# A change to a kernel

A Trainium2 kernel in raw Bass. Each change is traced through the code before it is run; then its result is given, and at the end why.

## The inputs

From the reference program:

~~~python
D_MODEL = 1024
BATCH = 1
SEQ = 512
DEPTH = 2
GRID_W = 64
CTX_LEN = 256
N_MIXERS = 2
N_FNET_LAYERS = (DEPTH + 1) // 2
N_RWKV_LAYERS = DEPTH // 2
N_VRES_LAYERS = N_RWKV_LAYERS - 1
FNET_GROUPS = 4
FNET_GROUP_DIM = D_MODEL // FNET_GROUPS
HEAD_SIZE = 64
N_HEADS = D_MODEL // HEAD_SIZE
D_DECAY_LORA = 64
D_AAA_LORA = 64
D_MV_LORA = 32
D_GATE_LORA = 128
N_DIRS = 2
N_EXPERTS = 16
D_EXPERT = 1024
CAPACITY_FACTOR = 2
NORM_EPS = 1e-6
LNX_EPS = 64e-5
HEAD_DIM = 64
N_GROUP_HEADS = 4
GROUP_WIDTH = N_GROUP_HEADS * HEAD_DIM
MIX_WIDTH = 4 * GROUP_WIDTH
MLA_Q_RANK = 256
MLA_KV_RANK = 128
MLA_NOPE = 64
MLA_ROPE = 32
MLA_V = 64
SWA_KV_HEADS = 2
SWA_WINDOW = 128
IDX_HEADS = 8
IDX_DIM = 32
DSA_TOPK = 256
FOX_HEADS = 4
D_FF = 4 * D_MODEL
ROPE_THETA = 10000.0
Q_BLOCK = 128
EPS = 1e-6
IN_WIDTH = sum(IN_SPLITS)
_drawn_inputs = setup_inputs
def setup_inputs(seed=0):
    out = dict(first_inputs(seed))
    for name, value in second_inputs(seed + 1).items():
        if name != "x":
            out[name + "_2"] = value
    return out
def setup_inputs(seed=0):
    import zlib
    import numpy as np
    out = dict(_drawn_inputs(seed))
    spreads = {}
    factors = {'ada_b': 3.033,
     'fnet_bo': 7.535,
     'rw_w1': 3.38,
     'rw_w2': 3.361,
     'rw_lnx_b': 8.0,
     'mla_q_norm_2': 8.0,
     'mla_kv_norm_2': 5.794,
     'swa_sinks_2': 8.0,
     'fox_b_f_2': 3.88}
    for name, (base, spread) in spreads.items():
        noise = np.random.default_rng([zlib.crc32(name.encode()), seed]).standard_normal(out[name].shape)
        drawn = base * np.exp(spread * noise) if base else spread * noise
        out[name] = __import__('jax').numpy.asarray(drawn.astype(out[name].dtype))
    for name, factor in factors.items():
        out[name] = (out[name] * factor).astype(out[name].dtype)
    return out
~~~

## The kernel

This version passes the check below. Parts that the changes do not touch are left out, as marked.

~~~python
import concourse.bass as bass
from concourse import mybir
from contextlib import ExitStack, contextmanager
import math
import numpy as np
D = 1024
KT = D // 128
NX, NC = 512, 256
NE = 16
CAPX, CAPC = 2 * NX // NE, 2 * NC // NE
FILL = CAPX + CAPC
HALF = 512
RING = 3
ADA_SLABS, FNET_SLABS, EXPERT_SLABS, RWKV_SLABS, LAYER_SLABS = 24, 3, 6, 9, 24
SLABS = ADA_SLABS + FNET_SLABS + 2 * NE * EXPERT_SLABS + RWKV_SLABS + 2 * LAYER_SLABS
WORK = 24 * 1024 + 256 + NX
CH, GC = 64, 4
NCH, NCX = (NX + NC) // CH, NX // CH
HEADS = 4
# ... lines 20 to 47 left out
for _name, _w in [("C", 2 * 129), ("S", 2 * 128), ("cx", 2 * 257), ("cc", 129), ("sx", 2 * 255), ("sc", 127), ("alt", 386), ("w128", 1024)]:
    FN[_name] = (_n, _n + _w)
    _n += _w
assert _n <= 4096
# ... lines 52 to 58 stand in the diff
for _d in range(2):
    _a = 1 - _d
    _z = [("z", _a, _j) for _j in range(1, 12)]
    RK_PE += [("x0", _d, _b) for _b in range(3)]
# ... lines 63 to 66 left out
    for _l in range(1, 6):
        RK_PE += [("T", _d, _l, _b) for _b in range(3)]
        for _b in range(3):
            RK_PE += [("XX", _d, _l, _b)] + [_z.pop(0) for _ in range(min(1, len(_z)))]
# ... lines 71 to 127 left out
AT_PE, AT_DVE, AT_ACT = [], [], []
# ... lines 129 to 157 left out
AT_BANK, AT_FREE = {}, {}
# ... lines 159 to 174 left out
        self.order, self.last = order, 0
    def next(self, *name):
        at = place_in(self.order, name)
        n, self.last = at - self.last, at
        assert n > 0, name
        return n
# ... lines 181 to 185 left out
        n, self.last = len(self.order) - self.last, 0
# ... lines 187 to 191 left out
    def at(self, more=0):
# ... lines 193 to 207 left out
EX_BANK = {
# ... lines 209 to 229 left out
class Side:
# ... lines 231 to 235 left out
    def add(self, name):
        self.t[name].n += 1
        return 1
    def next(self, name):
        self.t[name].n += 1
        return self.t[name].at()
    def first_bank(self):
        self.bank = 0
        return self.t["filled"].at()
# ... lines 245 to 248 left out
    def next_bank(self):
        self.bank += 1
        return self.K.banks[(self.bank - 1) % self.width]
    def source(self):
        return "more" if self.doubled and (self.t["slab"].n + self.t["more"].n) % (2 * RING) >= RING else "slab"
    def slot(self):
        name = self.source()
        return self.t[name].n % RING + (RING if name == "more" else 0)
    def landed(self):
        turn = self.t[self.source()]
        v = 16 * (turn.n // RING + 1)
        for i, per in turn.loops:
            v = i * (16 * per // RING) + v
        return v
    def next_slab(self):
        at = self.slot()
        self.t[self.source()].n += 1
        return self.K.ring[at]
    @contextmanager
    def loop(self, name, turns):
        first = {k: t.n for k, t in self.t.items()}
        with self.eng.Fori(0, turns) as i:
            for k, t in self.t.items():
                t.loops.append((i, PER.get(name, {}).get(k, 0)))
            yield i
            for k, t in self.t.items():
                t.loops.pop()
                got = t.n - first[k]
                if got and got != PER.get(name, {}).get(k, 0):
                    self.K.wrong.add((name, k, got))
                if got:
                    t.n = first[k] + PER.get(name, {}).get(k, 0) * turns
def build(nc, slabs_d, vecs_d, tabs1_d, tabs2_d, aux_d, lora_d, x_d, ctx_d, out_d, kv_d):
# ... lines 282 to 286 left out
    with stack:
        def sb(name, shape):
            return stack.enter_context(nc.sbuf_tensor(name, shape, f32))
        def sem(name):
            return stack.enter_context(nc.semaphore(name))
        ring = [sb(f"ring{s}", [128, KT, HALF]) for s in range(RING)]
        resx, resc = sb("resx", [128, KT, NX]), sb("resc", [128, KT, NC])
        hx, hc = sb("hx", [128, KT, NX]), sb("hc", [128, KT, NC])
# ... lines 295 to 298 left out
        work = sb("work", [128, WORK])
        P = [stack.enter_context(nc.psum_tensor(f"bank{i}", [128, 512], f32)) for i in range(8)]
        slab_loaded = [sem(f"slab_loaded{s}") for s in range(2 * RING)]
        at_pe, at_dve, at_act, pe_steps = (sem(n) for n in ("at_pe", "at_dve", "at_act", "pe_steps"))
        rk_pe, rk_dve, rk_act, rk_pool = (sem(n) for n in ("rk_pe", "rk_dve", "rk_act", "rk_pool"))
        kv_staged, kv_stored, k_loaded, v_loaded, g_loaded = (sem(n) for n in ("kv_staged", "kv_stored", "k_loaded", "v_loaded", "g_loaded"))
# ... lines 305 to 310 stand in the diff
        asked, answered, tables_loaded, aux_loaded, stored = (sem(n) for n in ("asked", "answered", "tables_loaded", "aux_loaded", "stored"))
        class K:
            wrong = set()
            banks = P
# ... lines 315 to 318 left out
        def cut(whole, at, *shape):
            n = math.prod(shape)
            v = whole[:, at:at + n]
            if len(shape) == 2:
                v = v.rearrange("p (a b) -> p a b", a=shape[0])
            if len(shape) == 3:
                v = v.rearrange("p (a b c) -> p a b c", a=shape[0], b=shape[1])
            return v
# ... lines 327 to 370 left out
        left, o = cut(work, o, 768), o + 768
        slot, o = cut(work, o, 768), o + 768
# ... lines 373 to 384 left out
        index = stack.enter_context(nc.sbuf_tensor("index", [128, 2], mybir.dt.uint32))
# ... lines 386 to 445 left out
        hxf, hcf, rcf = flat(hx), flat(hc), flat(resc)
# ... lines 447 to 466 left out
        o2 = o
# ... lines 468 to 473 left out
        KN, o = cut(work, o, 2, NX), o + 2 * NX
        VA, o = cut(work, o, 4, 256), o + 4 * 256
        S, o = cut(work, o, HEADS, NX), o + HEADS * NX
# ... lines 477 to 483 stand in the diff
        o = TAB1["chunk"][0]
        ranks = [None]
        for i in range(1, NX // 128):
# ... lines 487 to 489 left out
        assert o <= NTAB1, o
        cumk = rcf.rearrange("p (h n) -> p h n", h=HEADS)
        o = 1536
        aux = hcf[:, 0:o]
        pv, o = cut(hcf, o, 27), o + 32
        lf, o = cut(hcf, o, 4, HEADS), o + 16
        le, o = cut(hcf, o, 4, HEADS), o + 16
# ... lines 497 to 499 left out
        lows, sums, esink = ([cut(hcf, o + at + HEADS * j, HEADS) for j in range(2)] for at in (0, 8, 16))
        rstd2 = PT[:, 0, :]
# ... lines 502 to 505 left out
        TURN = {"cqi0": (Fm, 10, 32, None), "cqi1": (Fm, 11, 32, None), "cki": (Fm, 17, 32, None), "akr": (Fm, 16, 32, None),
# ... lines 507 to 518 left out
        def at_done(engine, l, *name):
            order, count = {"pe": (AT_PE, at_pe), "dve": (AT_DVE, at_dve), "act": (AT_ACT, at_act)}[engine]
# ... lines 521 to 525 left out
        def ex_count(order, l, i, name, first=0):
# ... lines 527 to 545 left out
        CHUNKED = "p (c n) -> p c n"
# ... lines 547 to 553 left out
        def _(sp):
# ... lines 555 to 567 left out
            def experts(l, first, apart):
                ahead = RING if l == 0 else 2 * RING
                others = {1: ("act", "g0"), 3: ("dve", "hid0"), 5: ("act", "g1"), 7: ("dve", "hid1"), 10: ("dve", "ys0"), 11: ("dve", "ys1")}
                def pair(i, last=False):
                    by_pe = 0
                    for q in range(12):
                        if q in others:
                            engine, step = others[q]
# ... lines 576 to 636 left out
        def _(pe):
            me = Side(pe, K)
            t = me.t
            def mm(out, lhsT, rhs, k, n):
                return pe.matmul(out, lhsT, rhs, start=(k == 0), stop=(k == n - 1))
            def square_sum(k, parts):
                pe.wait_ge(norm_act, me.next("na"))
                for sq, b, n in parts:
                    m = mm(b[:, 0:n], ones, sq[:, k, 0:n], k, KT)
                if k == KT - 1:
                    m.then_inc(norm_pe, me.add("np"))
            def scaled(k):
                pe.wait_ge(norm_dve, me.t["nd"].at(k + 1 - KT))
# ... lines 650 to 658 left out
            def dense(segs, first=None, then=None):
                pe.wait_ge(slab_loaded[me.slot()], me.landed())
                w = me.next_slab()
                for j in range(4):
                    for h, n in segs:
                        if me.reuses():
                            pe.wait_ge(drained, me.reused())
                        b = me.next_bank()
                        for k in range(KT):
                            if first and j == 0:
                                first(k)
                            m = mm(b[:, 0:n], w[:, k, j * 128:(j + 1) * 128], h[:, k, :], k, KT)
                        m.then_inc(filled, me.add("filled"))
                    if then:
                        then(j)
                pe.drain().then_inc(slab_used, 1)
# ... lines 675 to 776 left out
            def moe(l, ctx):
# ... lines 778 to 826 left out
                with me.loop("expert_ctx" if ctx else "expert", NE // 2) as i:
                    def bank(name):
                        b, engine, step, before = EX_BANK[ctx][name]
# ... lines 830 to 860 left out
                    def turned(h):
# ... lines 862 to 983 left out
            def banks(p, *name, after=()):
# ... lines 985 to 987 left out
                for engine in ("dve", "act", "pool"):
                    order = {"dve": RK_DVE, "act": RK_ACT, "pool": RK_POOL}[engine]
                    last = max(((-step[1], place_in(order, step[2:])) for step in list(after) + freed if step[0] == engine), default=None)
# ... lines 991 to 1101 left out
            with me.loop("pair", KT) as p:
# ... lines 1103 to 1135 left out
                assert rk.rest() == 0
# ... lines 1137 to 1140 left out
            head_sums(KT, "mean", Y, "dve", ("yf", 1))
            head_sums(KT, "var", sqs, "act", ("sq",))
            gate_product(KT)
            pe.wait_ge(*rk_done("dve", KT, "res"))
# ... lines 1145 to 1153 stand in the diff
            def at_ready(l, *name, after=()):
                for engine, order in (("dve", AT_DVE), ("act", AT_ACT)):
                    last = max((place_in(order, step[1:]) for step in list(after) + AT_FREE.get(name, []) if step[0] == engine), default=0)
                    if last:
                        pe.wait_ge(*at_done(engine, l, *order[last - 1]))
                pe.sem_inc(pe_steps)
                return P[AT_BANK[name]] if name in AT_BANK else None
            def at_slab():
                pe.wait_ge(slab_loaded[me.slot()], me.landed())
                return me.next_slab()
            with me.loop("layer", 2) as l:
# ... lines 1165 to 1174 left out
                def rotated(name):
                    out = at_ready(l, "rot", name, after=[("dve", "u", name)])
                    mm(out[:, :], tab2(f"rot{TURN[name][2]}"), sines[TURNED.index(name) % 3], 0, 1).then_inc(at_pe, ak.one("rot", name))
                def index_scores(i, half):
                    n = 128 * (i + 1)
                    for h in range(4 * half, 4 * half + 4):
                        out = at_ready(l, "ix", i, h, after=[("dve", "r", "cki")])
                        rows = slice(32 * (h % 4), 32 * (h % 4) + 32)
                        mm(out[:, 0:n], Fm[rows, 10 + h // 4, 128 * i:128 * i + 128], Fm[rows, 17, 0:n], 0, 1).then_inc(at_pe, ak.one("ix", i, h))
# ... lines 1184 to 1216 left out
                def turned(u, h):
# ... lines 1218 to 1288 left out
                pe.drain().then_inc(slab_used, 1)
# ... lines 1290 to 1304 left out
                pe.drain().then_inc(slab_used, 1)
# ... lines 1306 to 1312 left out
                pe.drain().then_inc(slab_used, 1)
# ... lines 1314 to 1320 left out
                pe.drain().then_inc(slab_used, 1)
# ... lines 1322 to 1324 left out
                for u in range(len(ATTENTION)):
# ... lines 1326 to 1333 left out
                    turned(u, 2)
                    times_values(u, 1)
                    turned(u, 3)
# ... lines 1337 to 1341 left out
                assert ak.rest() == 0
                pe.wait_ge(*at_done("act", l, "ot", len(ATTENTION) - 1))
                me.first_bank()
                dense_summed([(OT, NX)], [(sq2, P[0], NX)])
# ... lines 1346 to 1384 stand in the diff
                for b, n in parts:
                    act.activation(root[:, at:at + n], b[:, 0:n], ACT.Ln, bias=tiny, scale=1.0 / D)
                    at += n
                act.drain()
                act.activation(root[:, 0:at], root[:, 0:at], ACT.Exp, scale=-0.5).then_inc(norm_act, me.add("na"))
            def shifts(segs, l, which):
                for k in range(KT):
                    act.wait_ge(norm_dve, me.next("nd"))
                    for h, j in segs:
                        m = act.activation(h[:, k, :], h[:, k, :], ACT.Identity, bias=mod[:, l, 3 * which, k, j:j + 1])
                    m.then_inc(norm_act, me.add("na"))
            both = [(resx, sqx), (resc, sqc)]
            act.wait_ge(tables_loaded, 64)
            act.wait_ge(fed, 1)
            act.activation(cs[:, :, 0:2], vec("c").rearrange("p (k j) -> p k j", j=2), ACT.Silu)
            act.drain().then_inc(answered, me.add("answered"))
            tile_squares([(resx, sqx0), (resc, sqc0)], wait=False)
            root(rstd, [(P[6], NX), (P[7], NC)])
            act.wait_ge(norm_pool, 2)
            act.wait_ge(asked, me.next("asked"))
            for k in range(KT):
                act.activation(hx[:, k, 0:256], hx[:, k, 0:256], ACT.Identity, bias=mod[:, 0, 0, k, 0:1], scale=ghalf[:, k, 0:1])
                act.activation(hx[:, k, 257:512], hx[:, k, 257:512], ACT.Copy, scale=ghalf[:, k, 0:1]).then_inc(norm_act, me.add("na"))
# ... lines 1408 to 1411 left out
            act.drain().then_inc(answered, me.add("answered"))
# ... lines 1413 to 1415 left out
            def moe(l, ctx):
                tiles = 6 if ctx else 4
                act.wait_ge(asked, me.next("asked"))
                act.activation(aff[:, 0:tiles, :], aff[:, 0:tiles, :], ACT.Exp)
                act.drain().then_inc(answered, me.add("answered"))
                for j in range(2 * tiles):
                    tt, half = divmod(j, 2)
                    act.wait_ge(tok_filled, 12 * l + j + 1)
                    act.activation(htok[:, tt, 512 * half:512 * half + 512], P[1 + j % 6][:, :], ACT.Copy).then_inc(tok_drained, 1)
                def row_numbers(b, n):
                    act.wait_ge(index_summed, n)
                    act.activation(index[0:2 * CAPC, 1:2], b[0:2 * CAPC, 257:258], ACT.Copy)
                    act.activation(index[:, 0:1], b[:, 256:257], ACT.Copy).then_inc(index_ready, 1)
# ... lines 1429 to 1433 left out
                with me.loop("expert_ctx" if ctx else "expert", NE // 2) as i:
# ... lines 1435 to 1440 left out
                    def turned(h):
# ... lines 1442 to 1447 left out
                        act.activation(hidTx[:, 4 * h:4 * h + 4, :], ex_bank(l, f"T{h}x")[:, :].rearrange("p (q n) -> p q n", q=4),
                                       ACT.Copy).then_inc(ex_drained_act, 1)
# ... lines 1450 to 1458 left out
            for b, at, n, what in LORA:
                dst, func = {"w": (HW, ACT.Tanh), "a": (HA, ACT.Copy), "g": (HG, ACT.Sigmoid)}[what]
# ... lines 1461 to 1463 left out
            for what, half in WIDE:
                for b, m4, at, n in wide(what, half):
                    f = 4 * half + m4
                    dst = Rx[:, 1 + f, :] if what == "r" else {"k": Kst, "v": Vst}[what][:, f, at:at + n]
# ... lines 1468 to 1541 left out
            with me.loop("pair", KT) as p:
# ... lines 1543 to 1575 left out
                assert rk.rest() == 0
# ... lines 1577 to 1580 left out
            tile_squares([(resx, sqx3)])
            root(rstd, [(P[0], NX)])
            shifts([(hx, 0)], 1, 1)
            moe(1, False)
            act.wait_ge(asked, me.next("asked"))
            act.dma_start(tabs2, tabs2_d).then_inc(tables_loaded, 16)
            tile_squares([(resx, sq2)])
# ... lines 1588 to 1594 stand in the diff
                ak = Steps(AT_ACT)
                def copied(dst, src, *name, scale=1.0):
                    act.wait_ge(*at_done("pe", l, *name))
                    act.activation(dst, src, ACT.Copy, scale=scale).then_inc(at_act, ak.one(*name))
                def token_rows(dst, name, j, n):
                    copied(dst[:, 2 * j:2 * j + 2], at_bank(name, j)[:, 0:2 * n].rearrange("p (a n) -> p a n", a=2), name, j)
                def squared(name):
                    f = PLAIN[name]
                    act.wait_ge(*at_done("pe", l, "x", name))
                    act.activation(Fm[:, f, :], at_bank("x", name)[:, :], ACT.Copy)
                    act.activation(S[:, f, :], at_bank("x", name)[:, :], ACT.Square).then_inc(at_act, ak.one("x", name))
# ... lines 1606 to 1623 left out
                def weights_back(u, h):
# ... lines 1625 to 1628 left out
                    act.activation(copied_to, at_bank("T", u, h)[:, 0:n], ACT.Copy).then_inc(at_act, ak.one("pt", u, h))
                def rows_back(u):
# ... lines 1631 to 1633 left out
                    act.activation(OT[:, j:j + 2, 128 * i:128 * i + 128], at_bank("OT", u)[:, 0:256].rearrange("p (a n) -> p a n", a=2),
                                   ACT.Copy).then_inc(at_act, ak.one("ot", u))
# ... lines 1636 to 1650 left out
                act.activation(S[:, 0:2, :], S[:, 0:2, :], ACT.Exp, scale=-0.5).then_inc(at_act, ak.one("root"))
# ... lines 1652 to 1682 left out
                    if more:
                        exponentials(u + 1, (2, 3))
                rows_back(len(ATTENTION) - 1)
                assert ak.rest() == 0
# ... lines 1687 to 1694 stand in the diff
            act.wait_ge(stored, 16 * KT)
        @block.vector
        def _(v):
            me = Side(v, K)
# ... lines 1699 to 1701 left out
            def tt(out, a, b, op):
                v.tensor_tensor(out, a, b, op)
            def ts(out, a, s1, op0, s2=None, op1=None):
                if op1 is None:
                    v.tensor_scalar(out, a, s1, None, op0)
                else:
                    v.tensor_scalar(out, a, s1, s2, op0, op1)
# ... lines 1709 to 1712 left out
            def rooted():
                me.t["na"].n += KT + 1
                v.wait_ge(norm_act, me.t["na"].at())
            def scaled(segs, root, gain):
                for k in range(KT):
                    at = 0
                    for res, h, n, j in segs:
                        m = v.scalar_tensor_tensor(h[:, k, :], res[:, k, :], gain(k, j), root[:, at:at + n], ALU.mult, ALU.mult)
                        at += n
                    m.then_inc(norm_dve, me.add("nd"))
# ... lines 1723 to 1726 left out
            v.drain().then_inc(fed, me.add("fed"))
            v.wait_ge(tables_loaded, 64)
            t["answered"].n += 1
            for n in range(RING):
                v.wait_ge(filled, me.next("filled"))
                v.tensor_copy(adarow[:, n * 128:(n + 1) * 128], P[n][:, 0:128])
                v.drain().then_inc(drained, 1)
            with me.loop("ada", ADA_SLABS // RING - 1) as i:
                for n in range(RING):
                    v.wait_ge(filled, me.next("filled"))
                    pass_on()
                    v.tensor_copy(adarow[:, bass.ds((i + 1) * (RING * 128) + n * 128, 128)], P[n][:, 0:128])
                    v.drain().then_inc(drained, 1)
            v.drain().then_inc(fed, me.add("fed"))
            me.first_bank()
            mods = mod[:, :, :, :, :].rearrange("p l j k c -> p (l j k) c")
            for n in range(0, ADA_SLABS, 4):
                v.wait_ge(filled, me.next("filled"))
# ... lines 1745 to 1747 left out
                v.drain().then_inc(drained, 1)
# ... lines 1749 to 1756 left out
            v.drain().then_inc(asked, me.add("asked"))
# ... lines 1758 to 1764 left out
                v.tensor_scalar(hc[:, k, 129:256], hc[:, k, 129:256], ghalf[:, k, 1:2], None, ALU.mult).then_inc(norm_dve, me.add("nd"))
            me.first_bank()
            for pair in range(2):
                for _, _, n, part, j in FN_TILES:
# ... lines 1769 to 1771 left out
                    dst = part[0:n, w * pair:w * pair + w] if j is None else part[0:n, j, w * pair:w * pair + w]
# ... lines 1773 to 1786 left out
            for f in range(KT):
                for part in range(2):
                    v.wait_ge(filled, me.next("filled"))
                    b = me.next_bank()
                    for res, n, j, at in ((resx, NX, 0, 0), (resc, NC, 1, (257, 255)[part])):
                        half = n // 2
                        first, last = res[:, f, part:half + 1 - part], res[:, f, n - 1:half:-1]
                        near = b[:, at:at + half + 1 - 2 * part]
                        far = near[:, 1:half] if part == 0 else near
# ... lines 1796 to 1801 left out
            def moe(l, ctx):
                tiles = 6 if ctx else 4
                W = NX + NC * ctx
                segs = [segx, segc] if ctx else [segx]
# ... lines 1806 to 1834 left out
                for a, n, cap, first in ((0, NX, CAPX, 0.0), (NX, NC, CAPC, float(CAPX)))[:1 + ctx]:
                    part = left[0:NE, a:a + n]
# ... lines 1837 to 1923 left out
            def shifted(k):
                dxg, dc = diffs[k % 2][:, NC:NC + NX].rearrange("p (r c) -> p r c", c=64), diffs[k % 2][:, 0:NC]
                g = hxg[:, k, :, :]
                src, dst, edge = [
# ... lines 1928 to 1983 left out
            def level(p, d, l, b):
                v.wait_ge(*rk_done("pe", p, "XX", d, l, b))
                p4 = rk_bank("XX", d, l, b)[:, :].rearrange("p (x c n) -> p x c n", x=2, c=GC)
# ... lines 1987 to 2028 left out
            def masked_scores(p, d, b):
# ... lines 2030 to 2032 left out
                p3 = rk_bank("sk", d, b)[:, :].rearrange(CHUNKED, c=GC)
# ... lines 2034 to 2052 left out
            def chunk_matrices(p, d, b):
                cs_, xb = slice(GC * b, GC * b + GC), slice(GC * b - GC, GC * b)
                v.wait_ge(*rk_done("pe", p, "ar", d, b))
                p3 = rk_bank("ar", d, b)[:, :].rearrange(CHUNKED, c=GC)
# ... lines 2057 to 2060 left out
                p3 = rk_bank("bc", d, b)[:, 0:256].rearrange(CHUNKED, c=GC)
                v.tensor_tensor(Bc[d][:, cs_, :], p3, bc(ETd[d][:, cs_].unsqueeze(2), 128, GC, CH), ALU.mult).then_inc(rk_dve, rk.one("bc", d, b))
                if b:
                    v.wait_ge(*rk_done("pe", p, "y", d, b))
                    p2 = rk_bank("y", d, b)[:, 0:256]
# ... lines 2066 to 2142 left out
                v.scalar_tensor_tensor(resx[:, f, :], b[:, :], mod[:, 1, 2, f, 0:1], resx[:, f, :], ALU.mult, ALU.add).then_inc(norm_dve, me.add("nd"))
# ... lines 2144 to 2150 left out
            with me.loop("layer", 2) as l:
                ak = Steps(AT_DVE)
                def taken(name, step):
                    dst, j, d, scale = TURN[name]
# ... lines 2155 to 2161 left out
                def joined(name):
                    dst, j, d, scale = TURN[name]
# ... lines 2164 to 2208 left out
                segs = [(resx, hx, NX, 0)]
# ... lines 2210 to 2225 left out
                v.scalar_tensor_tensor(lf, lf, 0.0, le, ALU.min, ALU.subtract).then_inc(at_dve, ak.one("lf", 2))
# ... lines 2227 to 2235 left out
                v.wait_ge(*at_done("act", l, "root"))
# ... lines 2237 to 2281 left out
                assert ak.rest() == 0
                v.wait_ge(*at_done("act", l, "ot", len(ATTENTION) - 1))
                me.first_bank()
                for f in range(KT):
                    v.wait_ge(filled, me.next("filled"))
                    b = me.next_bank()
                    v.tensor_tensor(resx[:, f, :], resx[:, f, :], b[:, :], ALU.add).then_inc(norm_dve, me.add("nd"))
                v.drain().then_inc(drained, KT)
# ... lines 2290 to 2308 stand in the diff
        def _(pool):
            me = Side(pool, K)
            pool.wait_ge(norm_act, KT + 1)
            for res, u, n, at in ((resx, ux, NX, 0), (resc, uc, NC, NX)):
                pool.tensor_tensor(u, res[:, :, :], rstd[:, at:at + n].unsqueeze(1).to_broadcast([128, KT, n]), ALU.mult)
            pool.drain()
            for u, h, n, j in ((ux, hx, NX, 0), (uc, hc, NC, 1)):
                half = n // 2
                near, far = u[:, :, 1:half], u[:, :, n - 1:half:-1]
                pool.tensor_tensor(h[:, :, 1:half], near, far, ALU.add)
                pool.tensor_tensor(h[:, :, half + 1:n], near, far, ALU.subtract)
# ... lines 2320 to 2323 left out
            pool.wait_ge(slab_loaded[me.slot()], me.landed())
            pool.tensor_copy(w128[0:4, :], flat(me.next_slab())[0:4, FN["w128"][0]:FN["w128"][1]])
            for half in range(2):
                pool.wait_ge(slab_loaded[me.slot()], me.landed())
                w = me.next_slab()
                pool.tensor_tensor(wsum[0][:, 4 * half:4 * half + 4, :], w[:, 0:4, :], w[:, 4:8, :], ALU.add)
                pool.tensor_tensor(wsum[1][:, 4 * half:4 * half + 4, :], w[:, 0:4, :], w[:, 4:8, :], ALU.subtract).then_inc(norm_pool, 1)
            pool.wait_ge(rows_stored, 96)
            with pool.Fori(0, NE // 2) as i:
                pool.wait_ge(index_ready, i + 1)
                pool.sem_inc(pool_steps)
                pool.indirect_dma_start(rowsx, None, rows_d, bass.IndirectOffsetOnAxis(index[:, 0:1], 0)).then_inc(gathered, 16)
                pool.indirect_dma_start(rowsc, None, rows_d, bass.IndirectOffsetOnAxis(index[0:2 * CAPC, 1:2], 0)).then_inc(gathered, 16)
# ... lines 2337 to 2347 left out
            with me.loop("pair", KT) as p:
                for d in range(2):
# ... lines 2350 to 2362 left out
                            if l == 0:
                                pool.drain()
                                m = pool.tensor_tensor(XT[:, cs_, :], NL[:, cs_, :], eye2.unsqueeze(1).to_broadcast([128, GC, CH]), ALU.add)
                            m.then_inc(rk_pool, rk.one("nl", d, l, b))
# ... lines 2367 to 2372 stand in the diff
    f = np.float32
    p = np.arange(128)
    t1 = {}
    t1["ident"] = np.eye(128)
    t1["ones"] = np.ones((128, 128))
    t1["headones"] = (p[:, None] // 64 == p[None, :] // 64) * 1.0
    t1["iota_row"] = np.broadcast_to(np.arange(96), (128, 96))
    t1["rows"] = p[:, None] + 128.0 * np.arange(6)[None, :]
    t1["chunk"] = np.broadcast_to((np.arange(780) % 65 != 0) * 1.0, (128, 780))
# ... lines 2382 to 2392 left out
    t2 = {}
    pos = np.arange(512, dtype=f)
    for d in (64, 32):
        half = d // 2
# ... lines 2397 to 2413 left out
    first = np.zeros((128, 4096))
    def put(name, a, w):
        lo = FN[name][0]
        for j, at in enumerate(range(0, a.shape[0], 128)):
            part = a[at:at + 128]
# ... lines 2419 to 2423 left out
    for name, T, at in (("x", 512, 0), ("c", 256, 257)):
        half = T // 2
# ... lines 2426 to 2431 left out
def lay_out(i):
# ... lines 2433 to 2435 left out
    slabs = np.zeros((SLABS, 128, 4096), f)
    n = 0
    def add(w):
        nonlocal n
        k, cols = w.shape
        for c in range(0, cols, 512):
            part = w[:, c:c + 512]
            slabs[n].reshape(128, 8, 512)[:, 0:k // 128, 0:part.shape[1]] = part.reshape(k // 128, 128, -1).transpose(1, 0, 2)
            n += 1
    def moe(l):
        nonlocal n
        for e in range(0, NE, 2):
            def halves(w, h):
                nonlocal n
                for kk in range(2):
                    for j in range(2):
                        part = g[w][l, e + j][512 * kk:512 * kk + 512, 512 * h:512 * h + 512]
# ... lines 2453 to 2457 left out
            first = n
# ... lines 2459 to 2464 left out
    slabs[n] = fnet
    slabs[n][0:4, FN["w128"][0]:FN["w128"][1]] = wo[:, 128]
    far = np.concatenate([np.zeros((4, 1, D), f), wo[:, 255:128:-1]], 1)
# ... lines 2468 to 2486 left out
    mixed_rows = np.arange(D)
    mixed_rows[256:512] = 256 + swap
    aux = np.zeros((2, 128, 1536), f)
    nope = np.concatenate([np.arange(96 * h, 96 * h + 64) for h in range(4)])
    roped = [np.arange(96 * h + 64, 96 * h + 96) for h in range(4)]
    kv = np.concatenate([np.arange(128 * h, 128 * h + 64) for h in range(4)] + [np.arange(128 * h + 64, 128 * h + 128) for h in range(4)])
# ... lines 2493 to 2502 stand in the diff
            up_q[:, 256 + 64 * h:288 + 64 * h] = g["mla_w_uq_2"][l][:, roped[h]]
        aux[l][:, 0:1024] = up_q.reshape(2, 128, 512).transpose(1, 0, 2).reshape(128, 1024)
        aux[l][:, 1024:] = g["mla_w_ukv_2"][l][:, kv]
    assert n == SLABS, n
    def tiles(v):
        return v.reshape(-1, 128).T
    def rows(v):
        return np.broadcast_to(v.reshape(1, -1), (128, v.size))
    parts = {
        "c": np.stack([tiles(g["c"][0]), tiles(g["c_ctx"])], 2).reshape(128, 16),
# ... lines 2513 to 2538 left out
~~~

## The check

Each version is built for the chip and then run in the instruction-level simulator with its race detector on. The run must end, and the outputs must be finite and agree with the reference within bounds. A version can fail by a data race, a semaphore race, a deadlock, NaN or inf, wrong values, a read of memory that it has not written, or a refusal by the build. The simulator fills memory that was never written with NaN and refuses most reads of bytes that still belong to an earlier tile.

## Change 1, to the kernel above

~~~diff
--- before.py
+++ after.py
@@ -52,7 +52,7 @@
 PER = {
     "expert_ctx": dict(slab=12, fed=1),
     "expert": dict(slab=6, more=6, fed=1),
-    "layer": dict(slab=24, filled=48, fed=1, asked=1, answered=0, nd=32, na=18, np=2),
+    "layer": dict(slab=24, filled=8, fed=0, asked=1, answered=0, nd=32, na=18, np=2),
     "ada": dict(slab=3, filled=3, fed=0, asked=0, answered=0),
 }
 RK_PE, RK_DVE, RK_ACT, RK_POOL = [], [], [], []
@@ -305,6 +305,7 @@
         ex_filled, ex_drained, ex_drained_act = (sem(n) for n in ("ex_filled", "ex_drained", "ex_drained_act"))
         norm_dve, norm_act, norm_pe, norm_pool = (sem(n) for n in ("norm_dve", "norm_act", "norm_pe", "norm_pool"))
         mix_filled, mix_drained = sem("mix_filled"), sem("mix_drained")
+        ff_pe, ff_act, ff_drained, ff_made, ff_pool, ff_turned = (sem(n) for n in ("ff_pe", "ff_act", "ff_drained", "ff_made", "ff_pool", "ff_turned"))
         tok_filled, tok_drained, rows_stored = (sem(n) for n in ("tok_filled", "tok_drained", "rows_stored"))
         index_summed, index_ready, gathered, pool_steps = (sem(n) for n in ("index_summed", "index_ready", "gathered", "pool_steps"))
         slab_used, filled, drained, fed, mix_used = (sem(n) for n in ("slab_used", "filled", "drained", "fed", "mix_used"))
@@ -477,7 +478,31 @@
         PT, o = cut(work, o, HEADS, NX), o + HEADS * NX
         spare, o = cut(work, o, NX), o + NX
         assert o <= WORK, o
-        up = cut(work, o2, 32, NX)
+        FF = 24
+        RB = ("b11", "b21", "b22", "t1", "t2", "t3", "t4")
+        of, rows_b = o2, {}
+        for name in RB:
+            rows_b[name], of = cut(work, of, 8, 256), of + 8 * 256
+        sum_up = [[cut(work, of + 1024 * i + 512 * q, 4, 128) for q in range(2)] for i in range(4)]
+        sum_down = [cut(work, of + 1024 * i, 8, 128) for i in range(4)]
+        of += 4096
+        keep1, keep5, keep4 = (cut(work, of + 256 * i, 256) for i in range(3))
+        of += 3 * 256
+        c11, c12, c21, c22, u2, u3, u5 = (cut(work, of + 256 * i, 256) for i in range(7))
+        of += 7 * 256
+        assert of <= WORK
+        h_t = {"t1": hx[:, 0:4, 256:512], "t2": rcf[:, 0:1024].rearrange("p (k t) -> p k t", k=4),
+               "t3": rcf[:, 1024:2048].rearrange("p (k t) -> p k t", k=4), "t4": hcf[:, 0:1024].rearrange("p (k t) -> p k t", k=4)}
+        h_b = {"b11": hx[:, 0:4, 0:256], "b21": hx[:, 4:8, 0:256], "b22": hx[:, 4:8, 256:512], **h_t}
+        def ff_result(n, name):
+            j = ("p1", "p2", "p6", "p7", "p5", "p3").index(name) if name != "p4" else None
+            b, at = (6, 256 * (n % 2)) if j is None else (3 * (n % 2) + j // 2, 256 * (j % 2))
+            return P[b][:, at:at + 256]
+        def up_weights(w, q):
+            return {f"a{i + 1}{k + 1}": w[:, 4 * k:4 * k + 4, 256 * q + 128 * i:256 * q + 128 * i + 128] for i in range(2) for k in range(2)}
+        def down_weights(w):
+            w = w[:, :, :].rearrange("p a b -> p (a b)").rearrange("p (a b) -> p a b", a=16)
+            return {f"a{i + 1}{k + 1}": w[:, k:16:2, 128 * i:128 * i + 128] for i in range(2) for k in range(2)}
         sq2 = cut(work, o2, KT, NX)
         sines = [PT[:, j, :] for j in range(3)]
         relus = [PT[:, 3, :], spare, S[:, 3, :]]
@@ -1145,9 +1170,9 @@
             me.first_bank()
             dense_summed([(Rx[:, 1:KT + 1, :], NX)], [(sqx3, P[0], NX)])
             moe(1, False)
-            for _ in range(2):
+            for b in (P[0], P[7]):
                 for k in range(KT):
-                    square_sum(k, [(sq2, P[0], NX)])
+                    square_sum(k, [(sq2, b, NX)])
                 me.t["na"].n += 1
                 me.t["nd"].n += KT
             me.t["na"].n -= 1
@@ -1346,39 +1371,75 @@
                 me.t["na"].n += 1
                 me.t["nd"].n += 2 * KT
                 pe.wait_ge(drained, me.first_bank())
-                for sl in range(8):
-                    dense([(hx, NX)], first=scaled if sl == 0 else None)
-                pe.wait_ge(fed, me.next("fed"))
-                pe.wait_ge(drained, me.first_bank())
-                for half in range(2):
-                    banks = [me.next_bank() for _ in range(4)]
-                    for kg in range(4):
+                def block_of(n, a, sums, b, ready=None, turned=None, between=None, last=True):
+                    def term(name, left, right, each=None):
+                        count = left.shape[1]
+                        for k in range(count):
+                            if each:
+                                each(k)
+                            m = mm(ff_result(n, name), left[:, k, :], right[:, k, :], k, count)
+                            if name == "p3" and k == 0 and last:
+                                m.then_inc(slab_used, 1)
+                        return m
+                    def summed(step):
+                        pe.wait_ge(ff_pool, l * (4 * FF) + (4 * n + step))
+                        if turned:
+                            pe.wait_ge(ff_turned, l * 4 + step)
+                    if n >= 2:
+                        pe.wait_ge(ff_drained, l * FF + (n - 1))
+                    term("p1", a["a11"], b["b11"], ready and ready(0))
+                    term("p2", a["a12"], b["b21"], ready and ready(1))
+                    summed(1)
+                    term("p7", sums[2], b["t3"])
+                    summed(2)
+                    term("p5", sums[0], b["t1"])
+                    if between:
+                        between()
+                    summed(3)
+                    term("p6", sums[1], b["t2"])
+                    if turned:
+                        pe.wait_ge(ff_turned, l * 4 + 4)
+                    if n >= 1:
+                        pe.wait_ge(ff_act, l * FF + n)
+                    term("p4", a["a22"], b["t4"])
+                    pe.wait_ge(ff_pool, l * (4 * FF) + (4 * n + 4))
+                    term("p3", sums[3], b["b22"]).then_inc(ff_pe, 1)
+                def input_ready(half):
+                    return lambda k: scaled(4 * half + k)
+                for c in range(2):
+                    for sl in range(4):
                         pe.wait_ge(slab_loaded[me.slot()], me.landed())
                         w = me.next_slab()
-                        for j in range(4):
-                            for k in range(KT):
-                                m = mm(banks[j][:, :], w[:, k, j * 128:(j + 1) * 128], up[:, kg * KT + k, :], kg * KT + k, 32)
-                            if kg == 3:
-                                m.then_inc(filled, me.add("filled"))
-                                if 4 * half + j > 4:
-                                    square_sum(4 * half + j - 1, [(hx, P[0], NX)])
-                        pe.drain().then_inc(slab_used, 1)
-                        if (half, kg) == (1, 0):
-                            for k in range(4):
-                                square_sum(k, [(hx, P[0], NX)])
-                square_sum(KT - 1, [(hx, P[0], NX)])
+                        for q in range(2):
+                            first = (c, sl, q) == (0, 0, 0)
+                            block_of(12 * c + 2 * sl + q, up_weights(w, q), [z[q] for z in sum_up], h_b,
+                                     ready=input_ready if first else None, turned=first, last=q == 1)
+                    for j in range(4):
+                        pe.wait_ge(slab_loaded[me.slot()], me.landed())
+                        w = me.next_slab()
+                        def rows_ready(second):
+                            return lambda k: pe.wait_ge(ff_made, l * 32 + (16 * c + 2 * k + 1 + second))
+                        def tiles_summed():
+                            for k in (2 * j - 2, 2 * j - 1):
+                                square_sum(k, [(hx, P[7], NX)])
+                        block_of(12 * c + 8 + j, down_weights(w), sum_down, rows_b, ready=rows_ready if j == 0 else None,
+                                 between=tiles_summed if c and j else None)
+                for k in (KT - 2, KT - 1):
+                    square_sum(k, [(hx, P[7], NX)])
                 me.t["nd"].n += KT
         @block.scalar
         def _(act):
             me = Side(act, K)
             t = me.t
+            def tile_square(k, segs, wait=True):
+                if wait:
+                    act.wait_ge(norm_dve, me.next("nd"))
+                for res, sq in segs:
+                    m = act.activation(sq[:, k, :], res[:, k, :], ACT.Square)
+                m.then_inc(norm_act, me.add("na"))
             def tile_squares(segs, wait=True):
                 for k in range(KT):
-                    if wait:
-                        act.wait_ge(norm_dve, me.next("nd"))
-                    for res, sq in segs:
-                        m = act.activation(sq[:, k, :], res[:, k, :], ACT.Square)
-                    m.then_inc(norm_act, me.add("na"))
+                    tile_square(k, segs, wait)
             def root(root, parts):
                 act.wait_ge(norm_pe, me.next("np"))
                 at = 0
@@ -1588,7 +1649,7 @@
             root(rstd2, [(P[0], NX)])
             tile_squares([(resx, sq2)])
             with me.loop("layer", 2) as l:
-                root(rstd2, [(P[0], NX)])
+                root(rstd2, [(P[7], NX)])
                 me.t["nd"].n += KT
                 act.wait_ge(asked, me.next("asked"))
                 act.dma_start(aux, aux_d[l]).then_inc(aux_loaded, 16)
@@ -1687,8 +1748,19 @@
                 tile_squares([(resx, sq2)])
                 root(rstd2, [(P[0], NX)])
                 me.t["nd"].n += KT
-                tile_squares([(resx, hx)])
-            root(rstd2, [(P[0], NX)])
+                for n in range(FF):
+                    act.wait_ge(ff_pe, l * FF + (n + 1))
+                    if n:
+                        act.wait_ge(ff_drained, l * FF + n)
+                    act.activation(keep1, ff_result(n, "p1"), ACT.Copy)
+                    act.activation(keep5, ff_result(n, "p5"), ACT.Copy)
+                    act.activation(keep4, ff_result(n, "p4"), ACT.Copy).then_inc(ff_act, 1)
+                    if n > FF - 4:
+                        for k in (2 * (n - FF + 3), 2 * (n - FF + 3) + 1):
+                            tile_square(k, [(resx, hx)])
+                for k in (KT - 2, KT - 1):
+                    tile_square(k, [(resx, hx)])
+            root(rstd2, [(P[7], NX)])
             for k in range(KT):
                 act.wait_ge(norm_dve, me.next("nd"))
                 act.dma_start(out_d[128 * k:128 * k + 128, :], hx[:, k, :]).then_inc(stored, 16)
@@ -2290,19 +2362,51 @@
                 rooted()
                 scaled(segs, rstd2, lambda k, j: pv[:, 8 + k:9 + k])
                 me.first_bank()
-                for f in range(32):
-                    v.wait_ge(filled, me.next("filled"))
-                    b = me.next_bank()
-                    ts(up[:, f, :], b[:, :], 0.0, ALU.max)
-                    v.drain().then_inc(drained, 1)
-                    tt(up[:, f, :], up[:, f, :], up[:, f, :], ALU.mult)
-                v.drain().then_inc(fed, me.add("fed"))
-                me.first_bank()
-                for f in range(KT):
-                    v.wait_ge(filled, me.next("filled"))
-                    b = me.next_bank()
-                    v.tensor_tensor(resx[:, f, :], resx[:, f, :], b[:, :], ALU.add).then_inc(norm_dve, me.add("nd"))
-                v.drain().then_inc(drained, KT)
+                v.drain()
+                v.tensor_tensor(h_t["t3"], hx[:, 4:8, 256:512], hx[:, 0:4, 256:512], ALU.subtract).then_inc(ff_turned, 1)
+                v.drain()
+                v.tensor_tensor(h_t["t1"], hx[:, 0:4, 256:512], hx[:, 0:4, 0:256], ALU.subtract).then_inc(ff_turned, 1)
+                v.drain()
+                v.tensor_tensor(h_t["t2"], hx[:, 4:8, 256:512], h_t["t1"], ALU.subtract).then_inc(ff_turned, 1)
+                v.drain()
+                v.tensor_tensor(h_t["t4"], h_t["t2"], hx[:, 4:8, 0:256], ALU.subtract).then_inc(ff_turned, 1)
+                def combined(n, behind):
+                    v.wait_ge(ff_act, l * FF + (n + 1))
+                    tt(c11, keep1, ff_result(n, "p2"), ALU.add)
+                    tt(u2, keep1, ff_result(n, "p6"), ALU.add)
+                    v.drain()
+                    behind()
+                    tt(u3, u2, ff_result(n, "p7"), ALU.add)
+                    tt(u5, u2, keep5, ALU.add)
+                    v.drain()
+                    tt(c21, u3, keep4, ALU.subtract)
+                    tt(c22, u3, keep5, ALU.add)
+                    v.tensor_tensor(c12, u5, ff_result(n, "p3"), ALU.add).then_inc(ff_drained, 1)
+                    v.drain()
+                def squared(dst, c):
+                    return v.scalar_tensor_tensor(dst, c, 0.0, c, ALU.max, ALU.mult)
+                for c in range(2):
+                    for i in range(8):
+                        b11, b21, b22, t1, t2, t3, t4 = (rows_b[name][:, i, :] for name in RB)
+                        combined(12 * c + i, lambda: squared(b11, c11).then_inc(ff_made, 1))
+                        squared(c12, c12)
+                        squared(b22, c22)
+                        squared(b21, c21)
+                        v.drain()
+                        tt(t3, b22, c12, ALU.subtract)
+                        tt(t1, c12, b11, ALU.subtract)
+                        v.drain()
+                        tt(t2, b22, t1, ALU.subtract)
+                        v.drain()
+                        v.tensor_tensor(t4, t2, b21, ALU.subtract).then_inc(ff_made, 1)
+                    for j in range(4):
+                        near, far = slice(0, 256), slice(256, 512)
+                        combined(12 * c + 8 + j, lambda: tt(resx[:, 2 * j, near], resx[:, 2 * j, near], c11, ALU.add))
+                        for k, half, part in ((2 * j, far, c12), (2 * j + 1, near, c21), (2 * j + 1, far, c22)):
+                            m = v.tensor_tensor(resx[:, k, half], resx[:, k, half], part, ALU.add)
+                            if c and half == far:
+                                m.then_inc(norm_dve, me.add("nd"))
+                        v.drain()
             rooted()
             scaled([(resx, hx, NX, 0)], rstd2, lambda k, j: vec("final2")[:, k:k + 1])
         @block.gpsimd
@@ -2367,6 +2471,33 @@
                     masked_scores(p, 1 - d, 1)
                     masked_scores(p, 1 - d, 2)
                 assert rk.rest() == 0
+            me.t["slab"].n = SLABS - 2 * LAYER_SLABS - NE * EXPERT_SLABS // 2
+            with me.loop("layer", 2) as l:
+                me.t["slab"].n += 8
+                def sums(a, s1, s2, s3, s4):
+                    pool.tensor_tensor(s3, a["a11"], a["a21"], ALU.subtract).then_inc(ff_pool, 1)
+                    pool.tensor_tensor(s1, a["a21"], a["a22"], ALU.add).then_inc(ff_pool, 1)
+                    pool.drain()
+                    pool.tensor_tensor(s2, s1, a["a11"], ALU.subtract).then_inc(ff_pool, 1)
+                    pool.drain()
+                    pool.tensor_tensor(s4, a["a12"], s2, ALU.subtract).then_inc(ff_pool, 1)
+                for c in range(2):
+                    for sl in range(4):
+                        pool.wait_ge(slab_loaded[me.slot()], me.landed())
+                        w = me.next_slab()
+                        for q in range(2):
+                            n = 12 * c + 2 * sl + q
+                            if n < 2:
+                                pool.wait_ge(ff_turned, l * 4 + 1)
+                            else:
+                                pool.wait_ge(ff_pe, l * FF + (n - 1 if sl else 12 * c))
+                            sums(up_weights(w, q), *(z[q] for z in sum_up))
+                    for j in range(4):
+                        n = 12 * c + 8 + j
+                        pool.wait_ge(slab_loaded[me.slot()], me.landed())
+                        w = me.next_slab()
+                        pool.wait_ge(ff_pe, l * FF + n)
+                        sums(down_weights(w), *sum_down)
         if K.wrong:
             raise ValueError(f"counts of the loops: {sorted(K.wrong)}")
 def shape_tables():
@@ -2493,10 +2624,12 @@
     for l in range(2):
         add(g["w_in_2"][l][:, order])
         add(g["w_out_2"][l][mixed_rows])
-        add(g["w_up_2"][l])
-        for h in range(2):
-            for kg in range(4):
-                add(g["w_down_2"][l][kg * D:(kg + 1) * D, 512 * h:512 * h + 512])
+        for c in range(2):
+            add(g["w_up_2"][l][:, 2048 * c:2048 * c + 2048])
+            for j in range(4):
+                part = g["w_down_2"][l][2048 * c:2048 * c + 2048, 256 * j:256 * j + 256]
+                slabs[n].reshape(128, 16, 256)[:] = part.reshape(16, 128, 256).transpose(1, 0, 2)
+                n += 1
         up_q = np.zeros((256, 512), f)
         up_q[:, 0:256] = g["mla_w_uq_2"][l][:, nope]
         for h in range(4):
~~~

### Trace

1. Hunks in order.
 - `PER["layer"]`: filled 48 to 8, fed 1 to 0.
 - Six new semaphores `ff_*`.
 - The 32-row `up` buffer gives way to row buffers `RB`, sum buffers and `keep*`/`c*`/`u*` in `work`. `h_t`/`h_b` lie in `hx`, `rcf`, `hcf`. `ff_result` maps products to banks 0-6.
 - PE: the second square sum before the layers goes to `P[7]`.
 - PE: the feed-forward part becomes 24 `block_of` calls, with square sums into `P[7]` inside the last ones.
 - ACT: `tile_square` is split off; `root` reads `P[7]`; a loop of `FF` turns copies three products and squares tiles.
 - DVE: turned inputs, `combined`, squared rows, residual adds.
 - Pool: four weight sums per block.
 - Host: the slab order of up and down weights.

2. Counts. PE and DVE now use `filled` only for the output projection, 8 per layer, and DVE still does `v.drain().then_inc(drained, KT)` there, so `first_bank()` and `drained` advance together by 8. The removed `fed` wait and increment go as a pair. DVE's `nd`: 8 scaled + 8 adds + 8 scaled, plus in c=1 two `half == far` increments for each of four j, 8 more, giving 32. ACT's `na`: 8+1+8+1 = 18. These agree with `PER`.

3. Slabs. Per layer the new part takes 2*(4+4) = 16, and Pool skips 8, total 24. `SLABS` = 24+3+192+9+48 = 276; Pool starts at 276-48-48 = 180, and 180 % 3 = 0. The 48 subtracted are the experts' slabs taken from "more" (8 turns of 6). One `slab_used` per slab comes at p3's first matmul, when `last`. p3 reads `sums[3]` and not the slab, and Pool's last read of the slab is covered by `pe.wait_ge(ff_pool, l * (4 * FF) + (4 * n + 4))` just before it. Matmuls complete in program order by the Trainium skill's TensorE page, so the slab is free there.

4. PSUM banks. Block n uses 3*(n%2) .. +2 and half of bank 6. Could PE hit a bank being read? Block n≥2 waits `ff_drained` ≥ n-1, meaning block n-2 was combined. Bank 6 is shared by all n, and p4 waits `ff_act` ≥ n, so ACT has copied block n-1. ACT of block n waits `ff_drained` ≥ n before reading; DVE of block n waits `ff_act` ≥ n+1. The two readers therefore never meet in a bank. Groups within a bank (p1 then p2, p7 then p6, p5 then p3) run one after the other, so a `start` clears no open group, in line with the PSUM page.

5. First trip, l=0, n=0. p1 waits `scaled(0..3)`, p2 `scaled(4..7)`. `summed(1)` needs `ff_pool` 1 and `ff_turned` 1; Pool for n=0 waits `ff_turned` 1, which DVE gives after t3. p5 needs t1 (2), p6 needs t2 (3), p4 needs t4 (4). Each is produced by DVE without waiting for PE's block. t1 overwrites `hx[:, 0:4, 256:512]` after t3, its only other reader, and a drain. PE's p1 reads columns 0:256. Block 0 completes and `ff_pe` becomes 1.

6. Middle trip, n=8 (c=0, j=0). `rows_ready` waits `ff_made` 2k+1 for p1 and 2k+2 for p2; DVE makes two per i, 16 in all, from `combined(0..7)`. The last needs `ff_act` 8, hence `ff_pe` 8, reached when block 7 ends. PE at block 8 has passed that. Pool for n=8 waits `ff_pe` 8, also reached. Nothing circular here. `left.shape[1]` is 8 for `w[:, k:16:2]`, matching the eight rows of `b11`. For c=1, rows are rewritten only after `combined(12)` sees `ff_act` 13, thus after block 11.

7. Tail, c=1. n = 12+8+j: j=0 is block 20, j=1 is block 21, j=2 is 22, j=3 is 23. `between=tiles_summed if c and j else None`, so block 21 has tiles k=(0, 1), block 22 (2, 3), block 23 (4, 5). `between()` stands after p5 and before `summed(3)`, p6, p4 and p3. `square_sum` begins `pe.wait_ge(norm_act, me.next("na"))`. Who gives that increment for k=0, 1, and when?

8. ACT: `if n > FF - 4` holds first at n=21, with k = 2*(21-24+3) = 0 and 1. In that turn, the squares come after `act.wait_ge(ff_pe, l * FF + (n + 1))`, which at l=0 is 22. `ff_pe` is incremented once per block, by `term("p3", ...).then_inc(ff_pe, 1)`, the last matmul of the block. Blocks 0..20 give 21; the 22nd comes from block 21's p3.

9. So PE stands in block 21 between p5 and p6 awaiting the squares of tiles 0 and 1, while ACT stands at the top of turn 21 awaiting p3 of the same block 21. Could `norm_act` be ahead and let PE through? Before the loop ACT has emitted 8+1+8 beyond the common start, and PE has counted 8+1+8 (the `+1` of the second turn undone by `-= 1`). Within the layer ACT emits 18, and PE has 16 square waits plus one visible `+= 1`; the other skip is in left-out lines and must exist for the base to balance over its two layers. Even if it were placed so that waits ran one low, tile k=1 would need the increment of tile 0, which ACT has not made. `me.t["nd"].n` plays no part, since ACT stops at `ff_pe` earlier.

10. Could another engine break the cycle? `ff_pe` is incremented by nobody but PE, and the printed `norm_act` increments come from ACT only, whose next ones lie behind the same wait. DVE finishes `combined(20)` and stops at `ff_act` 22; Pool waits `ff_pe` 22 for block 22. All four stop, in layer 0, on every schedule.

11. Remaining places, for something met earlier. Pool's two-buffer sums for up blocks wait `ff_pe` ≥ n-1 (block n-2 over), and `s1`, `s2` are drained before use. `keep*` is rewritten only after `ff_drained` ≥ n, whose increment sits on the last of `c21`, `c22`, `c12`. ACT's squares into `hx` come after block 19, its last reader. DVE's PSUM operands are one per instruction, and Pool touches SBUF only. The new P[7] of the pre-layer sum follows norm waits after the experts; the left-out lines hold the bank's earlier readers, so that is open but not shown faulty. The `work` total is guarded by an assert; o2 is not printed.

12. Weighing: no earlier fault is shown by the printed lines. The circular wait of block 21 against ACT turn 21 is certain: `norm_act` needs `ff_pe` 22, and `ff_pe` 22 needs `norm_act`. The forecast is a hang in the first layer's feed-forward part.

Verdict before the run: it deadlocks (chance of passing: 3 in 100).

### Result

The version deadlocked.

~~~text
DeadlockException: Deadlock detected!
simulate(): machine quiescent with 13 timeline(s) still parked — deadlock:
  Core 0: ACT waits for PE, PE waits for ACT.
  The program has branches, so an instruction said to be still to come may never run.
  Core 0: ACT is stuck at I-10716 (EventSemaphore, just before kernel.py:1755): ff_pe (Sem128) is 21 and must be >= 22. PE I-7320 (Matmult, kernel.py:666) adds 1 on each pass of its loop, and PE is stuck in that loop at I-8503; 23 more instructions would add to it.
  Core 0: PE is stuck at I-8503 (Matmult, kernel.py:666): norm_act (Sem123) is 95 and must be >= 96. ACT I-9587 (Activation, kernel.py:1450) adds 1 on each pass of its loop, and ACT is stuck in that loop at I-10716; 18 more instructions would add to it.
  Core 0: DVE is stuck at I-14012 (TensorTensor, kernel.py:1775): ff_act (Sem129) is 21 and must be >= 22. ACT I-10572 (Activation, kernel.py:1757) adds 1 on each pass of its loop, and ACT is stuck in that loop at I-10716; 23 mo
~~~

## Trying a fix

Steps 7 to 9 already found this fault. ACT needs `ff_pe` 22, which is 21; PE stands in `square_sum` of block 21 with `norm_act` 95 of 96, before the p3 that would give it. A repair can square tiles 0 and 1 before that wait; turns 22 and 23 repeat the slip.

~~~diff
--- before.py
+++ after.py
@@ -1750,4 +1750,7 @@
                 me.t["nd"].n += KT
                 for n in range(FF):
+                    if n > FF - 4:
+                        for k in (2 * (n - FF + 3), 2 * (n - FF + 3) + 1):
+                            tile_square(k, [(resx, hx)])
                     act.wait_ge(ff_pe, l * FF + (n + 1))
                     if n:
@@ -1756,7 +1759,4 @@
                     act.activation(keep5, ff_result(n, "p5"), ACT.Copy)
                     act.activation(keep4, ff_result(n, "p4"), ACT.Copy).then_inc(ff_act, 1)
-                    if n > FF - 4:
-                        for k in (2 * (n - FF + 3), 2 * (n - FF + 3) + 1):
-                            tile_square(k, [(resx, hx)])
                 for k in (KT - 2, KT - 1):
                     tile_square(k, [(resx, hx)])
~~~

At turn 21 the squares now need only the residual adds after `combined(20)`, which rest on `ff_act` 21, already given by turn 20. PE can then finish block 21, and turns 22 and 23 follow alike. Writing `hx` stays safe, since ACT has already seen `ff_pe` 21 and block 19 was its last reader. The order and counts of `na` and `nd` are unchanged. The remaining risk is a hidden fault in the second layer or in the values. Chance of passing: 86 in 100.

The patched version passed the check.

The run confirms that both layers finish with the squares ahead of the `ff_pe` wait, and that no second fault lay behind the deadlock; the patched version was not run on a chip. The patch cures the fault. It gives up no square sum inside the blocks; in turns 21 to 23 ACT's copies now follow two squares. The two hunks are one move, tested together.

## Why change 1 failed

The deciding rule comes from the code: an increment cannot stand behind a wait that it must itself release. Before the change ACT ran `tile_squares([(resx, hx)])`, whose squares waited only for `norm_dve`, with no wait for PE between them. The hang guide of the Trainium skill names an unsatisfiable set of semaphore waits as a cause of kernel hangs, so a chip would hang too (not run).

The trace in hindsight. The forecast was right. Steps 7 to 9 decided it.

Step 11 is false in part: "wait `ff_pe` ≥ n-1 (block n-2 over)" misstates the wait for n = 12, where the code's `12 * c` gives the stricter 12, not 11, and for n = 0 and 1, which wait on `ff_turned`. The stricter count is needed, since `sum_up` and `sum_down` lie on the same columns of `work` and block 11 reads `sum_down`.

Step 9 rested on left-out lines for the other `na` skip; the message settles that PE lacked exactly one increment. Step 11 left the pre-layer use of `P[7]` and the `work` total open. The patched version keeps both, and the check accepted them.

To carry over. When a side job such as a square sum is slotted into the middle of a producer's block, check that the engine feeding it does not first wait, directly or through another engine, for an increment that the producer makes only after that job. Write out both engines' order for the first block that carries the job.
